# A change to a kernel

A Trainium2 kernel in Tile. Each change is traced through the code before it is run; then its result is given, and at the end why.

## The inputs

From the reference program:

~~~python
D_MODEL = 2048
BATCH = 1
SEQ = 256
DEPTH = 1
BLK = 128
EPS = 1e-6
NEG = -1e30
TINY = 1e-30
FORCE = 1e4
A_DILATIONS = (1, 4, 16)
A_WINDOWS = (128, 512, 2048)
A_GROUPS = 3
A_HEADS = 4
A_HD = 128
B_HEADS = 16
B_KV = 2
B_REP = B_HEADS // B_KV
B_HD = 64
CMP_LEN = 32
CMP_STRIDE = 16
CMP_HIDDEN = 128
SLC_LEN = 64
N_SEL = 16
WIN = 512
N_BRANCH = 2
X_HEADS = 4
X_HD = 128
N_MEM = 256
PEER_HEADS = 8
PEER_DK = 256
N_KEYS = 128
N_EXPERTS = N_KEYS * N_KEYS
PEER_TOPK = 16
PEER_V_SCALE = 0.25
A_QKV_COLS = 3 * A_GROUPS * A_HEADS * A_HD
B_Q_COLS = B_HEADS * B_HD
B_KV_COLS = 3 * 2 * B_KV * B_HD
B_GATE_COLS = B_HEADS * 3
MERGE_COLS = N_BRANCH * D_MODEL
IN_COLS = A_QKV_COLS + B_Q_COLS + B_KV_COLS + B_GATE_COLS + MERGE_COLS
SPLITS = [A_QKV_COLS, A_QKV_COLS + B_Q_COLS, A_QKV_COLS + B_Q_COLS + B_KV_COLS, A_QKV_COLS + B_Q_COLS + B_KV_COLS + B_GATE_COLS]
kernel_name = 'hybrid_dilated_nsa_peer_block'
_drawn_inputs = setup_inputs
def setup_inputs(seed: int = 0) -> dict:
    key = jax.random.key(seed)
    ks = jax.random.split(key, 25)
    L, D = DEPTH, D_MODEL
    def nrm(k, shape, scale):
        return jax.random.normal(k, shape, jnp.float32) * scale
    def gain(k, shape):
        return 1.0 + 0.01 * jax.random.normal(k, shape, jnp.float32)
    return {
        'x': nrm(ks[0], (BATCH, SEQ, D), 1.0),
        'mem': nrm(ks[1], (BATCH, N_MEM, D), 1.0),
        'norm_mix': gain(ks[2], (L, D)),
        'w_in': nrm(ks[3], (L, D, IN_COLS), D ** -0.5),
        'w_cmp_k1': nrm(ks[4], (L, CMP_LEN * B_HD, CMP_HIDDEN), (CMP_LEN * B_HD) ** -0.5),
        'w_cmp_k2': nrm(ks[5], (L, CMP_HIDDEN, B_HD), CMP_HIDDEN ** -0.5),
        'pe_cmp_k': nrm(ks[6], (L, CMP_LEN, B_HD), 0.1),
        'w_cmp_v1': nrm(ks[7], (L, CMP_LEN * B_HD, CMP_HIDDEN), (CMP_LEN * B_HD) ** -0.5),
        'w_cmp_v2': nrm(ks[8], (L, CMP_HIDDEN, B_HD), CMP_HIDDEN ** -0.5),
        'pe_cmp_v': nrm(ks[9], (L, CMP_LEN, B_HD), 0.1),
        'w_up_a': nrm(ks[10], (L, A_HEADS * A_HD, D), (A_HEADS * A_HD) ** -0.5),
        'w_up_b': nrm(ks[11], (L, B_HEADS * B_HD, D), (B_HEADS * B_HD) ** -0.5),
        'w_out': nrm(ks[12], (L, D, D), D ** -0.5),
        'norm_x': gain(ks[13], (L, D)),
        'norm_mem': gain(ks[14], (L, D)),
        'w_xq': nrm(ks[15], (L, D, X_HEADS * X_HD), D ** -0.5),
        'w_xkv': nrm(ks[16], (L, D, 2 * X_HEADS * X_HD), D ** -0.5),
        'w_xo': nrm(ks[17], (L, X_HEADS * X_HD, D), (X_HEADS * X_HD) ** -0.5),
        'norm_ffn': gain(ks[18], (L, D)),
        'w_pq': nrm(ks[19], (L, D, PEER_HEADS * PEER_DK), D ** -0.5),
        'sub_keys1': nrm(ks[20], (L, N_KEYS, PEER_DK // 2), (PEER_DK // 2) ** -0.5),
        'sub_keys2': nrm(ks[21], (L, N_KEYS, PEER_DK // 2), (PEER_DK // 2) ** -0.5),
        'expert_u': nrm(ks[22], (L, N_EXPERTS, D), D ** -0.5),
        'expert_v': nrm(ks[23], (L, N_EXPERTS, D), PEER_V_SCALE),
        'norm_final': gain(ks[24], (D,)),
    }
def setup_inputs(seed=0):
    import zlib
    import numpy as np
    out = dict(_drawn_inputs(seed))
    spreads = {}
    factors = {'norm_mix': 5.828,
     'pe_cmp_k': 8.0,
     'norm_x': 8.0,
     'norm_mem': 8.0,
     'norm_ffn': 34.336,
     'norm_final': 32.179}
    for name, (base, spread) in spreads.items():
        noise = np.random.default_rng([zlib.crc32(name.encode()), seed]).standard_normal(out[name].shape)
        drawn = base * np.exp(spread * noise) if base else spread * noise
        out[name] = __import__('jax').numpy.asarray(drawn.astype(out[name].dtype))
    for name, factor in factors.items():
        out[name] = (out[name] * factor).astype(out[name].dtype)
    return out
~~~

## The kernel

This version passes the check below. Parts that the changes do not touch are left out, as marked.

~~~python
from contextlib import ExitStack, contextmanager
import numpy as np
import concourse.bacc as _bacc
import concourse.bass as bass
import concourse.tile as tile
from concourse import mybir
from concourse.bass_utils import run_bass_kernel_spmd
F32 = mybir.dt.float32
R = mybir.dt.float32r
U32 = mybir.dt.uint32
AF = mybir.ActivationFunctionType
ALU = mybir.AluOpType
AX = mybir.AxisListType
PSUM = bass.MemoryType.PSUM
D = 2048
T = 256
KT = D // 128
EPS = 1e-6
NEG = -1e30
TINY = 1e-30
DIL = (1, 4, 16)
XSCALE = 128.0 ** -0.5
BSCALE = 0.125
A_SLOPES = [float(np.float32(2.0 ** (-8.0 * (i + 1) / 12))) for i in range(12)]
B_SLOPES = [float(np.float32(2.0 ** (-8.0 * (i + 1) / 16))) for i in range(16)]
ROW_NAMES = ("norm_mix", "norm_x", "norm_mem", "norm_ffn")
NA = 160
GROUPS = ((192, 64, 2), (160, 32, 4))
NE1 = 76
NPF = 7
GA = 4
LAG = 3
RATE = 0.415
SYNC = mybir.DependencyInfo(mybir.DependencyClass.Sync, mybir.DependencyReason.DATA)
class Ctx:
    pass
class Banks:
    def __init__(self, pool, tags):
        self.pool, self.tags, self.n = pool, tags, 0
    def tile(self, shape, dt, name):
        self.n += 1
        return self.pool.tile(shape, dt, name=name, tag=self.tags[(self.n - 1) % len(self.tags)])
def drain(gen):
    for _ in gen:
        pass
def setup(tc, I, out):
    c = Ctx()
    c.tc, c.nc, c.I, c.out = tc, tc.nc, I, out
    nc = c.nc
    c.guards = []
    def pool(name, bufs=1, space=None, side=None):
        kw = {}
        if space is not None:
            kw["space"] = space
        if side is not None:
            kw["side"] = side
        g = tc.tile_pool(name=name, bufs=bufs, **kw)
        return g, g.__enter__()
    c.pool = pool
    c.g_const, c.cp = pool("const")
    c.g_raw, c.rawp = pool("raw", 3)
    c.g_hl, c.hlp = pool("hl", 4)
    c.g_rp, c.rp = pool("rp")
    c.g_pp, c.pp = pool("ps", 1, PSUM)
# ... lines 65 to 68 left out
    c.ident = c.cp.tile([128, 128], F32, name="ident")
    nc.sync.dma_start(c.ident[:], I["cst"][:, 0:128])
    c.gains = c.cp.tile([128, 4, KT], F32, name="gains")
    nc.scalar.dma_start(c.gains[:], I["gains"])
    c.iota = c.cp.tile([128, 128], F32, name="iota")
    nc.gpsimd.dma_start(c.iota[:], I["cst"][:, 128:256])
    c.mhalf = c.cp.tile([128, 2], F32, name="mhalf")
    nc.gpsimd.memset(c.mhalf[:], -0.5)
    return c
def rpage(c, shape, name):
    tag = c.rfree.pop(0)
    t = c.rp.tile(shape, R, name=name, tag=tag)
    return t, tag
def tick(c):
    c.n_tick += c.rate
    if c.n_tick < 1:
        return
    c.n_tick -= 1
    for g in list(c.bg):
        try:
            with tc_after(c, [c.last_sub, c.last_mm, c.last_act]):
                next(g)
            return
        except StopIteration:
            c.bg.remove(g)
def pipeline(items):
    depth = max(len(i) for i in items)
    for t in range(len(items) + depth - 1):
        for s in reversed(range(depth)):
            i = t - s
            if 0 <= i < len(items) and s < len(items[i]):
                items[i][s]()
        yield
def finish_bg(c):
    while c.bg:
        drain(c.bg.pop(0))
def split_unit(c, src, cols=512, raw=None, hl=None):
    nc = c.nc
    if raw is None:
        raw = c.rawp.tile([128, 2, 512], F32, name="raw", tag="raw")
    nc.sync.dma_start(raw[:, :, :cols], src)
    res = []
    for k in range(2):
        if hl is None:
            h = c.hlp.tile([128, 512], R, name="wh")
            l = c.hlp.tile([128, 512], R, name="wl")
# ... lines 115 to 120 left out
def proj_tok(c, unit, nk, X, evac, cols=512):
    nc = c.nc
    ps = [c.pj.tile([128, 512], F32, name="pj") for _ in range(2)]
# ... lines 124 to 136 left out
    for hf in range(2):
        evac(hf, ps[hf])
def first_x(c, X):
    c.xz = c.cp.tile([128, 512], R, name="xz")
    c.nc.scalar.copy(c.xz[:, 0:256], X(0)[0].bitcast(F32))
    c.nc.scalar.activation(c.xz[:, 256:512], c.ident[:, 0:1].to_broadcast([128, 256]), AF.Copy, scale=0.0)
def proj_col(c, unit, nk, X, evac, step, pre=None, mid=None):
    nc = c.nc
    ps = [c.pj.tile([128, 2, 256], F32, name="pj") for _ in range(2)]
# ... lines 146 to 166 left out
    for i in range(2):
        evac(i, ps[i])
def sumsq(c, ss, hf, nb, x, tmp):
    nc = c.nc
    if hf == 0:
        nc.scalar.activation(tmp[:, 0, :], x, AF.Square, accum_out=ss[:, hf, nb:nb + 1])
    else:
        nc.vector.scalar_tensor_tensor(tmp[:, 1, :], x, 1.0, x, ALU.mult, ALU.mult,
                                       accum_out=ss[:, hf, nb:nb + 1])
def rstd_of(c, ss, name):
    nc = c.nc
    ms = c.cp.tile([128, 2], F32, name=name + "_ms", tag="ms", bufs=2)
    rs = c.cp.tile([128, 2], F32, name=name + "_rs", tag="rs", bufs=2)
    nc.vector.reduce_sum(ms[:], ss[:], axis=AX.X)
    nc.vector.tensor_scalar(ms[:], ms[:], 1.0 / D, EPS, ALU.mult, ALU.add)
    nc.gpsimd.tensor_tensor(rs[:], ms[:], c.mhalf[:], op=ALU.pow)
    return rs
def rstd_row(c, rs, psp, pstag, name):
    nc = c.nc
    ps = psp.tile([128, 512], F32, name=pstag)
    for hf in range(2):
        nc.tensor.matmul(ps[:, hf * 128:hf * 128 + 128], rs[:, hf:hf + 1].to_broadcast([128, 128]), c.ident[:],
                         start=True, stop=True)
    row = c.cp.tile([128, 256], F32, name=name, tag="rsrow", bufs=2)
    nc.scalar.copy(row[:], ps[:, 0:256])
    return row
@contextmanager
def tc_after(c, insts):
    with ExitStack() as st:
        for i in insts:
            st.enter_context(c.tc.issue_after(i))
        yield
def new_ss(c, name):
    return c.cp.tile([128, 2, 4], F32, name=name, tag="ss", bufs=2)
def gain_T(c, src, dst, gi, nb, psp, pstag, qs=(0, 1)):
    nc = c.nc
    for q in qs:
        ps = psp.tile([128, 2, 256], F32, name=pstag)
# ... lines 205 to 215 left out
def split_ps(c, h, l, ps):
    c.nc.scalar.copy(h, ps)
    c.nc.vector.tensor_sub(l, ps, h.bitcast(F32))
def phase1(c):
    nc, I, pool = c.nc, c.I, c.pool
# ... lines 221 to 223 left out
    def page(shape, name, dt=F32):
        p, tag = free.pop(0)
        return p.tile(shape, dt, name=name, tag=tag), (p, tag)
    scp, trp, pvp = Banks(c.pp, ["s0", "s1"]), Banks(c.pp, ["tr"]), Banks(c.pp, ["pv"])
    cst = I["cst"]
    tmp, tmp_s = page([128, 2, 512], "sqtmp")
    xs = [page([128, 2, 512], f"x{nb}") for nb in range(4)]
    for nb in range(4):
        for hf in range(2):
# ... lines 233 to 235 left out
    N = lambda kt: (nT[kt // 4][0][0][:, kt % 4, :], nT[kt // 4][1][0][:, kt % 4, :])
# ... lines 237 to 240 left out
    def x_T(nb):
        stats["last"] = gain_T(c, lambda hf: xsrc(hf, nb), N, 0, nb, turns, "tx")
    def ahead(u):
        if u in (1, 3, 5):
            x_T((u + 1) // 2)
        if u == 6:
            with tc_after(c, stats["last"]):
                for nb in range(4):
                    for hf in range(2):
                        sumsq(c, ss, hf, nb, xsrc(hf, nb), tmp)
            stats["rs"] = rstd_of(c, ss, "n0")
        if u == 7:
            stats["row"] = rstd_row(c, stats["rs"], trp, "tr", "row0")
# ... lines 254 to 257 left out
    aq, ak, av = [], [], []
    def to_cols(t, row):
        def f(i, ps):
            nc.vector.tensor_mul(t[:, 2 * i:2 * i + 2, :], ps[:], row[:, None, :].to_broadcast([128, 2, 256]))
        return f
# ... lines 263 to 266 left out
    free.extend(s for _, s in xs)
    for g in range(3):
        ak.append(page([128, 4, 256], f"ak{g}"))
    for g in range(3):
        av.append(page([128, 2, 512], f"av{g}"))
    def to_tok(t, rs):
        def f(hf, ps):
            nc.scalar.activation(t[:, hf, :], ps[:], AF.Copy, scale=rs[:, hf:hf + 1])
        return f
    mem = [page([128, 2, 512], f"mem{nb}") for nb in range(4)]
    mT = [(page([128, 4, 256], f"mh{i}", R), page([128, 4, 256], f"ml{i}", R)) for i in range(4)]
    M = lambda kt: (mT[kt // 4][0][0][:, kt % 4, :], mT[kt // 4][1][0][:, kt % 4, :])
# ... lines 279 to 284 left out
        for nb in range(4):
# ... lines 286 to 293 left out
        for nb in range(4):
# ... lines 295 to 312 left out
    free.extend(s for _, s in mem)
    attA, attB = pool("att", 2, side="right")
    ya = [page([128, 4, 256], "yah", R), page([128, 4, 256], "yal", R)]
    def item_a(hf, h, sh):
# ... lines 317 to 321 left out
        def scores():
            banks = [scp.tile([128, 2, 256], F32, name="sc") for _ in range(2)]
# ... lines 324 to 327 left out
            S = v["S"] = attB.tile([128, 4, 256], F32, name="S")
            st = v["st"] = attB.tile([128, 8], F32, name="st", bufs=4)
# ... lines 330 to 334 left out
        def exps():
            S, st = v["S"], v["st"]
            nc.scalar.activation(S[:, 0:3, :nk], S[:, 0:3, :nk], AF.Exp, bias=st[:, 1:2], scale=XSCALE,
                                 accum_out=st[:, 2:3])
            nc.vector.reciprocal(st[:, 3:4], st[:, 2:3])
        def flip():
            PT = v["PT"] = attB.tile([128, 8, 128], F32, name="PT")
            for i0 in range(0, len(pairs), 4):
                grp = pairs[i0:i0 + 4]
                tr = trp.tile([128, 4, 128], F32, name="tr")
                for i, (g, kt) in enumerate(grp):
                    nc.tensor.transpose(tr[:, i, :], v["S"][:, g, kt * 128:kt * 128 + 128], c.ident[:])
                (nc.scalar.copy if i0 else nc.vector.tensor_copy)(PT[:, i0:i0 + len(grp), :], tr[:, :len(grp), :])
        def values():
            if h == 0:
                sh["pv"] = pvp.tile([128, 4, 128], F32, name="pv")
                sh["O"] = attB.tile([128, 4, 128], F32, name="O", bufs=1)
            pv = sh["pv"]
            for i, (g, kt) in enumerate(pairs):
                nc.tensor.matmul(pv[:, h, :], v["PT"][:, i, :], av[g][0][:, kt, h * 128:h * 128 + 128],
                                 start=i == 0, stop=i == len(pairs) - 1)
            nc.scalar.activation(sh["O"][:, h, :], pv[:, h, :], AF.Copy, scale=v["st"][:, 3:4])
        def out_t():
            tr = trp.tile([128, 4, 128], F32, name="tr")
            for k in range(4):
                nc.tensor.transpose(tr[:, k, :], sh["O"][:, k, :], c.ident[:])
            split_ps(c, ya[0][0][:, :, q0:q0 + 128], ya[1][0][:, :, q0:q0 + 128], tr[:])
        return [scores, exps, flip, values] + ([out_t] if h == 3 else [])
    def attn_a():
        items = []
        for hf in range(2):
            sh = {}
            items += [item_a(hf, h, sh) for h in range(4)]
        yield from pipeline(items)
        free.extend(s for _, s in aq + ak + av)
        yield
# ... lines 371 to 378 left out
    gates = c.cp.tile([128, 2, 48], F32, name="gates")
    def ev_kv(hf, ps):
        nc.scalar.activation(vtok[:, hf, 0:256], ps[:, 0:256], AF.Copy, scale=rs0[:, hf:hf + 1])
        nc.scalar.activation(gates[:, hf, :], ps[:, 256:304], AF.Sigmoid, scale=rs0[:, hf:hf + 1])
# ... lines 383 to 385 left out
    kc = c.cp.tile([128, 32], F32, name="kc")
    vcbd = attB.tile([128, 4, 128], F32, name="vcbd", bufs=1)
    mg = []
    def compress():
# ... lines 390 to 395 left out
        perm = attB.tile([128, 128], F32, name="perm", bufs=1)
# ... lines 397 to 399 left out
        for which in range(2):
            w2s.append(attB.tile([128, 128], F32, name="w2"))
            nc.gpsimd.dma_start(w2s[-1][:], I["w2"][which])
            pes.append(attB.tile([128, 16], F32, name="pe"))
            nc.gpsimd.dma_start(pes[-1][:], I["pe"][which])
        yield
        for which in range(2):
            w1 = w1s[which]
            ps = trp.tile([128, 512], F32, name="tr")
# ... lines 409 to 422 left out
            hp = pvp.tile([128, 512], F32, name="pv")
# ... lines 424 to 428 left out
            hid = attB.tile([128, 4, 32], F32, name="hid", bufs=1)
# ... lines 430 to 448 left out
    def item_c(hf, sh):
        q0 = hf * 128
        v = {}
        def scores():
            cs = trp.tile([128, 16, 16], F32, name="tr")
            for r in range(8):
                nc.tensor.matmul(cs[:, 2 * r:2 * r + 2, :].rearrange("p a b -> p (a b)"),
                                 bq[r // 4][0][:, r % 4, q0:q0 + 128], kc[:], start=True, stop=True)
            Sc = v["Sc"] = attB.tile([128, 16, 16], F32, name="Sc", bufs=1)
            st = v["st"] = attB.tile([128, 2, 16], F32, name="cst16")
            nc.vector.scalar_tensor_tensor(Sc[:].rearrange("p a b -> p (a b)"), cs[:].rearrange("p a b -> p (a b)"),
                                           BSCALE, cmask[:, 128 + hf * 256:384 + hf * 256], ALU.mult, ALU.add)
            nc.vector.reduce_max(st[:, 0, :], Sc[:], axis=AX.X)
            nc.vector.tensor_sub(Sc[:], Sc[:], st[:, 0, :][:, :, None].to_broadcast([128, 16, 16]))
        def exps():
            Sc, st = v["Sc"], v["st"]
            nc.scalar.activation(Sc[:], Sc[:], AF.Exp)
            okc = cmask[:, 640 + hf * 16:656 + hf * 16]
            nc.vector.tensor_mul(Sc[:], Sc[:], okc[:, None, :].to_broadcast([128, 16, 16]))
            nc.vector.reduce_sum(st[:, 0, :], Sc[:], axis=AX.X)
            nc.vector.tensor_scalar_max(st[:, 0, :], st[:, 0, :], TINY)
            nc.vector.reciprocal(st[:, 1, :], st[:, 0, :])
            nc.vector.tensor_mul(st[:, 0, :].rearrange("p (r g) -> p r g", g=2),
                                 st[:, 1, :].rearrange("p (r g) -> p r g", g=2),
                                 gates[:, hf, :].rearrange("p (g r b) -> p r g b", g=2, b=3)[:, :, :, 0])
            nc.vector.tensor_mul(Sc[:], Sc[:], st[:, 0, :][:, :, None].to_broadcast([128, 16, 16]))
        def flip():
            ct = trp.tile([128, 2, 128], F32, name="tr")
            for i in range(2):
                nc.tensor.transpose(ct[:, i, :], v["Sc"][:, 8 * i:8 * i + 8, :].rearrange("p a b -> p (a b)"), c.ident[:])
            sh["PcT"] = attB.tile([128, 2, 128], F32, name="PcT")
            nc.scalar.copy(sh["PcT"][:], ct[:])
        return [scores, exps, flip]
    def item_b(hf, r, sh):
# ... lines 483 to 487 left out
        def scores():
            sc = [scp.tile([128, 2, 256], F32, name="sc") for _ in range(2)]
# ... lines 490 to 494 left out
            S = v["S"] = attB.tile([128, 4, 256], F32, name="S")
            st = v["st"] = attB.tile([128, 4, 4], F32, name="stb")
# ... lines 497 to 502 left out
        def exps():
            S, st = v["S"], v["st"]
            for j in range(4):
                e = nc.scalar.activation(S[:, j, :nk], S[:, j, :nk], AF.Exp, bias=st[:, 1, j:j + 1], scale=BSCALE,
                                         accum_out=st[:, 2, j:j + 1])
            c.last_exp = e.ins
            nc.vector.tensor_scalar_max(st[:, 2, :], st[:, 2, :], TINY)
            nc.vector.reciprocal(st[:, 3, :], st[:, 2, :])
            nc.vector.tensor_mul(st[:, 0, :].rearrange("p (a b) -> p a b", a=2),
                                 st[:, 3, :].rearrange("p (a b) -> p a b", a=2),
                                 gates[:, hf, :].rearrange("p (g r b) -> p g r b", g=2, b=3)[:, :, r, 1:3])
            nc.vector.tensor_mul(S[:, :, :nk], S[:, :, :nk], st[:, 0, :][:, :, None].to_broadcast([128, 4, nk]))
        def flip():
            PT = v["PT"] = attB.tile([128, 8, 128], F32, name="PT")
            for i0 in range(0, len(pairs), 4):
                tr = trp.tile([128, 4, 128], F32, name="tr")
                for i, (j, kt) in enumerate(pairs[i0:i0 + 4]):
                    nc.tensor.transpose(tr[:, i, :], v["S"][:, j, kt * 128:kt * 128 + 128], c.ident[:])
                (nc.scalar.copy if i0 else nc.vector.tensor_copy)(PT[:, i0:i0 + 4, :], tr[:])
        def values():
            if r % 4 == 0:
                sh["pv"] = pvp.tile([128, 4, 128], F32, name="pv")
# ... lines 525 to 536 left out
    def attn_b():
        yield from compress()
        c.rate = 0.5
        items = []
        for hf in range(2):
            sh = {}
            items.append(item_c(hf, sh))
            items += [item_b(hf, r, sh) for r in range(8)]
        yield from pipeline(items)
# ... lines 546 to 551 left out
        def ev(hf, ps, t=t):
            nc.scalar.activation(t[0][:, hf, :], ps[:], AF.Copy, scale=rs0[:, hf:hf + 1])
# ... lines 554 to 563 left out
    for nb in range(4):
        nc.gpsimd.dma_start(xr[nb][0][:], I["x"][:, nb * 512:nb * 512 + 512].rearrange("(h p) f -> p h f", p=128))
    mx = [(rpage(c, [128, 4, 256], f"mxh{i}"), rpage(c, [128, 4, 256], f"mxl{i}")) for i in range(4)]
    MX = lambda kt: (mx[kt // 4][0][0][:, kt % 4, :], mx[kt // 4][1][0][:, kt % 4, :])
    YA = lambda kt: (ya[0][0][:, kt, :], ya[1][0][:, kt, :])
    YB = lambda kt: (yb[2 * (kt // 4)][0][:, kt % 4, :], yb[2 * (kt // 4) + 1][0][:, kt % 4, :])
    def gate_ev(t):
        def f(hf, ps):
            nc.vector.tensor_mul(t[:, hf, :], t[:, hf, :], ps[:])
        return f
    def mix_T(nb):
        ga = mg[nb][0]
        for q in range(2):
            ps = trp.tile([128, 2, 256], F32, name="tr")
            for k in range(2):
                for hf in range(2):
                    o = (2 * q + k) * 128
                    nc.tensor.transpose(ps[:, k, hf * 128:hf * 128 + 128], ga[:, hf, o:o + 128], c.ident[:])
            split_ps(c, mx[nb][0][0][:, 2 * q:2 * q + 2, :], mx[nb][1][0][:, 2 * q:2 * q + 2, :], ps[:])
    for nb in range(4):
        ga, gb = mg[nb][0], mg[4 + nb][0]
# ... lines 585 to 588 left out
        for hf in range(2):
            nc.vector.tensor_add(ga[:, hf, :], ga[:, hf, :], gb[:, hf, :])
    def add_ev(t):
        def f(hf, ps):
            nc.vector.tensor_add(t[:, hf, :], t[:, hf, :], ps[:])
        return f
    xk, xk_s = page([128, 4, 256], "xk")
    def last_mix():
        yield
        mix_T(3)
# ... lines 599 to 603 left out
    free.extend(s for _, s in mg + ya + yb)
# ... lines 605 to 607 left out
    XN = lambda kt: (xn[kt // 4][0][0][:, kt % 4, :], xn[kt // 4][1][0][:, kt % 4, :])
# ... lines 609 to 611 left out
    for nb in range(4):
        proj_tok(c, lambda u, b=nb: I["w_out"][b, u], KT, MX, add_ev(xr[nb][0]))
        def x_T(nb=nb):
            gain_T(c, lambda hf: hsrc(hf, nb), XN, 1, nb, trp, "tr")
            if nb == 0:
                first_x(c, XN)
            for hf in range(2):
                sumsq(c, ssx, hf, nb, hsrc(hf, nb), tmp)
            if nb == 3:
                norm_x["rs"] = rstd_of(c, ssx, "nx")
                norm_x["row"] = rstd_row(c, norm_x["rs"], trp, "tr", "rowx")
# ... lines 623 to 626 left out
    def last_x():
        yield
        x_T()
# ... lines 630 to 638 left out
    for hf in range(2):
        q0 = hf * 128
        sc = [scp.tile([128, 2, 256], F32, name="sc") for _ in range(2)]
        for h in range(4):
            nc.tensor.matmul(sc[h // 2][:, h % 2, :], xq[:, h, q0:q0 + 128], xk[:, h, :], start=True, stop=True)
        S = attB.tile([128, 4, 256], F32, name="S")
        st = attB.tile([128, 4, 4], F32, name="stb")
# ... lines 646 to 654 left out
    for hf in range(2):
        q0 = hf * 128
        S, st = xatt[hf]
        PT = attB.tile([128, 8, 128], F32, name="PT")
        for i0 in range(2):
            tr = trp.tile([128, 4, 128], F32, name="tr")
# ... lines 661 to 664 left out
        pv = c.pj.tile([128, 4, 128], F32, name="pv")
        O = attB.tile([128, 4, 128], F32, name="O")
# ... lines 667 to 675 left out
    for hf in range(2):
        q0 = hf * 128
        tr = Banks(c.pp, [("tr", "pv")[hf]]).tile([128, 4, 128], F32, name="tr")
# ... lines 679 to 681 left out
    XO = lambda kt: (xo[0][0][:, kt, :], xo[1][0][:, kt, :])
# ... lines 683 to 686 left out
    def f_T(nb):
        gain_T(c, lambda hf: hsrc(hf, nb), c.FN, 3, nb, trp, "tr")
        if nb == 0:
            first_x(c, c.FN)
        for hf in range(2):
            sumsq(c, ssf, hf, nb, hsrc(hf, nb), tmp)
        nc.sync.dma_start(c.h3[:, nb * 512:nb * 512 + 512].rearrange("(h p) f -> p h f", p=128), xr[nb][0][:])
    def last_f():
        yield
        f_T(3)
        c.rsf = rstd_of(c, ssf, "nf")
        c.rowf = rstd_row(c, c.rsf, trp, "tr", "rowf")
    for nb in range(4):
        proj_tok(c, lambda u, b=nb: I["w_xo"][b, u], 4, XO, add_ev(xr[nb][0]))
# ... lines 701 to 703 left out
    fT += [rpage(c, [128, 2, 2, 256], f"f{i}") for i in (6, 7)]
    c.bg.append(last_f())
    c.pq0 = []
    proj_col(c, lambda u: I["w_pq"][0, u], KT, c.FN, lambda i, ps: c.pq0.append(ps), tk)
    finish_bg(c)
    attX.__exit__(None, None, None)
    for g in (c.g_p1, c.g_pr):
        g.__exit__(None, None, None)
def phase2(c):
    nc, I, pool = c.nc, c.I, c.pool
    g_s2, sp = pool("s2")
    g_ga, gap = pool("ga")
    g_w, wp = pool("wt")
    wta = wp.tile([128, NE1, NA], F32, name="wta")
    flat = wta[:].rearrange("p e n -> p (e n)")
    g_q, qp = pool("rt", side="right")
    skp = Banks(c.pp, ["s0", "s1"])
    up = Banks(c.pp, ["b0", "b1", "b2", "b3", "tr", "pv"])
    eT = [sp.tile([128, NA], F32, name=f"eT{i}") for i in range(3)]
    state = {"E": 0, "N": 0, "wtb": None, "unit": 0, "g": 0.0, "rate": RATE, "early": 0, "done": 0}
    selm = sp.tile([128, len(GROUPS), 128], F32, name="selm")
    nc.gpsimd.dma_start(selm[:], I["sel"])
    identr = qp.tile([128, 128], R, name="identr")
    nc.scalar.copy(identr[:], c.ident[:])
    sk = qp.tile([128, 2, 128], F32, name="sk")
    nc.gpsimd.dma_start(sk[:], I["sub_keys"])
    repk = qp.tile([128, sum(k for _, _, k in GROUPS), 128], F32, name="repk")
    nc.gpsimd.dma_start(repk[:], I["rep"])
    grp = []
    o = 0
    for gi, (t0, n, k) in enumerate(GROUPS):
        cc = 128 // k
        grp.append({"t0": t0, "n": n, "k": k, "cc": cc, "sum": selm[:, gi, :],
                    "rep": [repk[:, o + j, :] for j in range(k)],
                    "idx": sp.tile([128, cc], U32, name=f"idx{gi}"), "gate": sp.tile([128, cc], F32, name=f"gate{gi}"),
                    "a": sp.tile([128, cc], F32, name=f"a{gi}"), "rs": sp.tile([128, 1], F32, name=f"rs{gi}")})
        o += k
    v = qp.tile([128, 2, 16, 16], F32, name="v")
    ix = qp.tile([128, 2, 16, 16], U32, name="ix")
    ixk = qp.tile([128, 2, 16, 16], U32, name="ixk")
    key = qp.tile([128, 16], U32, name="key")
    nc.vector.tensor_scalar_mul(key[:], c.iota[:, 0:16], 128.0)
    vs = qp.tile([128, 2, 8, 16], F32, name="vs")
    ci = qp.tile([128, 2, 8, 16], U32, name="ci")
    cands = {}
    def top16(vals, idx, src, tmp):
        nc.vector.max(vals[:, 0:8], src)
        nc.vector.max_index(idx[:, 0:8], vals[:, 0:8], src)
        nc.vector.match_replace(tmp, vals[:, 0:8], src, -3.0e38)
        nc.vector.max(vals[:, 8:16], tmp)
        nc.vector.max_index(idx[:, 8:16], vals[:, 8:16], tmp)
    efs = [qp.tile([128, 4, 128], F32, name=f"ef{hf}") for hf in range(2)]
    def route(b, hf, sb):
        for j in range(4):
            a = 4 * b + j
            tmp = qp.tile([128, 256], F32, name="tmp", bufs=2)
            top16(v[:, hf, a, :], ix[:, hf, a, :], sb[:, j, :], tmp[:, 0:128])
            if j % 2:
                h = a // 2
                cand = qp.tile([128, 16, 16], F32, name=f"cand{hf}", bufs=2)
                nc.gpsimd.tensor_tensor(cand[:], v[:, hf, 2 * h, :][:, :, None].to_broadcast([128, 16, 16]),
                                        v[:, hf, 2 * h + 1, :][:, None, :].to_broadcast([128, 16, 16]), op=ALU.add)
                cands[h, hf] = cand
            yield
        nc.vector.tensor_tensor(ixk[:, hf, 4 * b:4 * b + 4, :], ix[:, hf, 4 * b:4 * b + 4, :],
                                key[:, None, :].to_broadcast([128, 4, 16]), op=ALU.bitwise_or)
        for h in (2 * b, 2 * b + 1):
            tmp = qp.tile([128, 256], F32, name="tmp", bufs=2)
            top16(vs[:, hf, h, :], ci[:, hf, h, :], cands.pop((h, hf))[:].rearrange("p a b -> p (a b)"), tmp[:])
            yield
        cif = ci[:, hf, 2 * b:2 * b + 2, :].rearrange("p b c -> p (b c)")
        for s in range(2):
            at = qp.tile([128, 2, 16], U32, name="at", bufs=2)
            nc.vector.tensor_scalar(at[:].rearrange("p b c -> p (b c)"), cif, (240, 15)[s], (3, 7)[s],
                                    ALU.bitwise_and, ALU.logical_shift_left)
            eq = qp.tile([128, 2, 16, 16], U32, name="eq", bufs=1)
# ... lines 780 to 783 left out
            nc.vector.tensor_reduce(efs[hf][:, s, b * 32:b * 32 + 32], eq[:].rearrange("p k c j -> p (k c) j"),
                                    axis=AX.X, op=ALU.min)
            yield
    def gates(hf, hs):
        n = hs.stop - hs.start
        gs = qp.tile([128, 2, 8], F32, name="gs")
        g3 = efs[hf][:, 2, 16 * hs.start:16 * hs.stop].rearrange("p (a c) -> p a c", c=16)
        v3 = vs[:, hf, hs, :]
        nc.vector.tensor_sub(g3, v3, v3[:, :, 0:1].to_broadcast([128, n, 16]))
        yield
        yield
        nc.scalar.activation(g3, g3, AF.Exp)
        yield
        nc.vector.reduce_sum(gs[:, 0, 0:n], g3, axis=AX.X)
        nc.vector.reciprocal(gs[:, 1, 0:n], gs[:, 0, 0:n])
        nc.vector.tensor_mul(g3, g3, gs[:, 1, 0:n][:, :, None].to_broadcast([128, n, 16]))
    def give(b):
        ef = efs[1]
        sl = slice(32 * b, 32 * b + 32)
        nc.vector.scalar_tensor_tensor(ef[:, 3, sl], ef[:, 0, sl], 128.0, ef[:, 1, sl], ALU.mult, ALU.add)
        yield from gates(1, slice(2 * b, 2 * b + 2))
        for _ in range(LAG):
            yield
        for g in grp:
            k, w = g["k"], 32 // g["k"]
            ps = skp.tile([128, 2, w], F32, name="sc")
            for j in range(k):
                nc.tensor.matmul(ps[:], g["rep"][j], ef[:, 2:4, 32 * b + j * w:32 * b + j * w + w],
                                 start=j == 0, stop=j == k - 1)
            nc.scalar.copy(g["gate"][:, b * w:b * w + w], ps[:, 0, :])
            nc.vector.tensor_copy(g["idx"][:, b * w:b * w + w], ps[:, 1, :])
            if b == 0:
                pr = skp.tile([128, 1], F32, name="sc")
                for j in range(k):
                    nc.tensor.matmul(pr[:], g["rep"][j], c.rsf[:, 1:2], start=j == 0, stop=j == k - 1)
                nc.scalar.copy(g["rs"][:], pr[:])
        yield
    def turned(hf):
        na = min(128, NA - 128 * hf)
        for i in range(3):
            ps = skp.tile([128, 128], F32, name="sc")
            nc.tensor.transpose(ps[:], efs[hf][:, i, :], c.ident[:])
            nc.scalar.copy(eT[i][:, hf * 128:hf * 128 + na], ps[:, 0:na])
    def paced(ins):
        c.tc.add_manual_dep(ins.ins, c.last_sub.name, SYNC, reason="pace")
    def rows():
        gn = gap.tile([128, D], F32, name="ga", tag="ga", bufs=GA)
        for g in grp:
            x = g["x"] = gap.tile([128, D], F32, name="gx", tag="gx", bufs=2)
            for k in range(g["k"]):
                paced(nc.gpsimd.dma_start(x[k * g["n"]:(k + 1) * g["n"], :], c.h3[g["t0"]:g["t0"] + g["n"], :]))
        paced(nc.gpsimd.dma_start(gn[:], I["norm_ffn"].to_broadcast([128, D])))
        def norm():
            for g in grp:
                nc.vector.scalar_tensor_tensor(g["x"][:], g["x"][:], g["rs"][:], gn[:], ALU.mult, ALU.mult)
        return norm
    def fetch(g, i, table, use):
        t = gap.tile([128, D], F32, name="ga", tag="ga", bufs=GA)
        paced(nc.gpsimd.indirect_dma_start(out=t[:], out_offset=None, in_=table,
                                           in_offset=bass.IndirectOffsetOnAxis(ap=g["idx"][:, i:i + 1], axis=0)))
        return lambda: use(g, i, t)
    def dot(g, i, t):
        nc.vector.scalar_tensor_tensor(t[:], t[:], 1.0, g["x"][:], ALU.mult, ALU.mult, accum_out=g["a"][:, i:i + 1])
        if i == g["cc"] - 1:
            nc.scalar.activation(g["a"][:], g["a"][:], AF.Gelu_apprx_tanh)
            nc.vector.tensor_mul(g["a"][:], g["a"][:], g["gate"][:])
    def add(g, i, t):
        if i == 0:
            g["acc"] = gap.tile([128, D], F32, name="acc", tag="gx", bufs=2)[:]
            nc.vector.tensor_scalar_mul(g["acc"], t[:], g["a"][:, 0:1])
        else:
            nc.vector.scalar_tensor_tensor(g["acc"], t[:], g["a"][:, i:i + 1], g["acc"], ALU.mult, ALU.add)
    steps = [rows]
    for b in range(4):
        for g in grp:
            steps += [lambda g=g, i=i: fetch(g, i, I["ur"], dot) for i in range(b * g["cc"] // 4, (b + 1) * g["cc"] // 4)]
    for g in grp:
        steps += [lambda g=g, i=i: fetch(g, i, I["vr"], add) for i in range(g["cc"])]
    steps.insert(len(steps) - grp[1]["cc"] + 8, lambda: fold(grp[0]))
    def fold(g):
        for nb in range(4):
            z = c.pp.tile([128, 512], F32, name="zf", tag=state["spare"][nb % 2])
            r = share_sums(g, z, nb)
            x = state["hres"][nb][r, 1, :]
            nc.vector.tensor_add(x, x, z[r, :])
        return lambda: None
    def share_sums(g, z, nb):
        r = slice(g["t0"] - 128, g["t0"] - 128 + g["n"])
        nc.tensor.matmul(z[r, :], g["sum"][:, r], g["acc"][:, nb * 512:nb * 512 + 512], start=True, stop=True,
                         skip_group_check=True)
        return r
    def gathered():
        wait = []
        for st in steps:
            wait.append(st())
            if len(wait) == GA:
                wait.pop(0)()
            yield
        for w in wait:
            w()
    gq = []
    gather = gathered()
    def gtick():
        state["unit"] += 1
        if not gq:
            return
        if state["unit"] == 256:
            state["rate"] = (len(steps) - state["done"] - state["early"] - 1) / 250
        state["g"] += state["rate"]
        while state["g"] >= 1 and gq:
            state["g"] -= 1
            drainstep()
    def drainstep():
        state["done"] += 1
        try:
            next(gq[0])
        except StopIteration:
            gq.pop(0)
    def spread():
        g_q.__exit__(None, None, None)
        state["g2"], wbp = pool("wtb", side="right")
        wtb = state["wtb"] = wbp.tile([128, 128 - NE1, NA], F32, name="wtb")
        c.rate, c.n_tick = (NA // 4 + 1) / (236 - state["unit"]), 0
        for n0 in range(0, NA, 4):
            gp = skp.tile([128, 4, 128], F32, name="gp")
            for j in range(4):
                n = n0 + j
                oh1 = sp.tile([128, 128], F32, name="oh1", bufs=6)
                oh2 = sp.tile([128, 128], F32, name="oh2", bufs=6)
# ... lines 913 to 934 left out
    def tk():
        state["pq"] = state.get("pq", 0) + 1
        if state["pq"] % 6 == 0 and len(ahead) < NPF:
            i = len(ahead)
            nc.sync.dma_start(pf[i], I["u"][i // 8, i % 8])
            ahead.append(pf[i])
        tick(c)
        if "from" in state and state["pq"] - state["from"] >= 4 and state["early"] < grp[0]["cc"] // 4:
            state["from"] = state["pq"]
            early()
    def early():
        state["early"] = state.get("early", 0) + 1
        next(gather)
    def last():
        yield from gates(0, slice(0, 8))
        for _ in range(LAG):
            yield
        turned(0)
        turned(1)
        yield
        yield from spread()
    for b in range(4):
        qt = qp.tile([128, 4, 256], F32, name="qt", bufs=1)
# ... lines 958 to 963 left out
        def scores(b=b, qt=qt):
            if b == 0:
                next(gather)
            sb = [page(1024 * NPF + 512 * b, 512).rearrange("p (a b) -> p a b", a=4),
                  qp.tile([128, 4, 128], F32, name="sb", bufs=2)]
            for hf in (1, 0):
                ps = skp.tile([128, 4, 128], F32, name="sc")
# ... lines 971 to 986 left out
        if b == 0:
            for k0 in range(0, KT, 3):
                n = min(3, KT - k0)
                ps = skp.tile([128, 3, NA], F32, name="sc")
# ... lines 991 to 996 left out
    xr = [c.rp.tile([128, 6, NA], F32, name=f"xr{i}", tag=f"rp{i}") for i in range(3)]
    raws = Banks(None, [(c.rawp, "raw")] * 3 + [(c.rp, f"rp{i}") for i in range(3, 8)]
)
    def load(src):
        raws.n += 1
        p, tag = raws.tags[(raws.n - 1) % len(raws.tags)]
        t = p.tile([128, 2, 512], F32, name="raw", tag=tag)
        nc.sync.dma_start(t[:], src)
        return t
# ... lines 1006 to 1009 left out
    for b in range(32):
        e0 = 4 * b
        ps = [up.tile([128, 512], F32, name="up") for _ in range(4)]
# ... lines 1013 to 1027 left out
        for j in range(4):
            e = e0 + j
            wt = wta[:, e, :] if e < NE1 else state["wtb"][:, e - NE1, :]
            if Nd:
                gl = sp.tile([128, NA], F32, name="gl", bufs=5)
# ... lines 1033 to 1040 left out
    yt = [c.pp.tile([128, 512], F32, name=f"y_{t}", tag=t) for t in tags]
# ... lines 1042 to 1045 left out
    def mm(e, d, raw):
        wt = wta[:, e, :] if e < NE1 else state["wtb"][:, e - NE1, :]
        o = yt[d // 3][:, d % 3 * NA:d % 3 * NA + NA]
        c.last_mm = c.last_sub = nc.tensor.matmul(o, raw[:, d // 4 % 2, d % 4 * 128:d % 4 * 128 + 128], wt,
                                      start=e == 0 and d % 3 == 0, stop=e == 127, skip_group_check=True).ins
    kept = {}
    for e in range(128):
        for u in range(2):
            raw = load(I["v"][e, u])
            for d in range(8 * u, 8 * u + 8):
                if e < 126:
                    mm(e, d, raw)
                else:
                    kept[e, d] = raw
            gtick()
        if e == 44:
            for nb in range(4):
                nc.gpsimd.dma_start(hres[nb], c.h3[:, nb * 512:nb * 512 + 512].rearrange("(h p) f -> p h f", p=128))
            for i in range(2):
                nc.gpsimd.dma_start(gb[i], I["norm_final"][:, i * 1024:i * 1024 + 1024].to_broadcast([128, 1024])
                                    .rearrange("p (a b) -> p a b", a=2))
    while gq:
        drainstep()
    ysb = [c.hlp.tile([128, 512], F32, name="ysb", tag="wh") for i in range(4)]
    ysb += [c.hlp.tile([128, 512], F32, name="ysb", tag="wl") for i in range(2)]
    sq = c.rawp.tile([128, 2, 512], F32, name="sq", tag="raw")
    fin = c.cp.tile([128, 2, 8], F32, name="fin")
    ss, rs = [fin[:, hf, 0:4] for hf in range(2)], [fin[:, hf, 5:6] for hf in range(2)]
    n1 = NA - 128
    def close(i):
        ds = range(3 * i, min(3 * i + 3, KT))
        for d in ds:
            for e in (126, 127):
                mm(e, d, kept[e, d])
        w = len(ds) * NA
        (nc.scalar.copy if i % 2 else nc.vector.tensor_copy)(ysb[i][:, 0:w], yt[i][:, 0:w])
    def turn(nb):
        zt = (spare, tags[0:2], tags[2:4], spare)[nb]
        z = [c.pp.tile([128, 512], F32, name=f"z{h}", tag=zt[h]) for h in range(2)]
        y = [ysb[d // 3][:, d % 3 * NA:d % 3 * NA + NA] for d in range(4 * nb, 4 * nb + 4)]
        for i in range(4):
            nc.tensor.transpose(z[0][:, i * 128:i * 128 + 128], y[i][:, 0:128], c.ident[:])
        for i in range(4):
            nc.tensor.matmul(z[1][0:n1, i * 128:i * 128 + 128], y[i][:, 128:NA], c.ident[:], start=i == 0, stop=True,
                             skip_group_check=True)
        share_sums(grp[1], z[1], nb)
        for hf in range(2):
            x = hres[nb][:, hf, :]
            n = 128 if hf == 0 else GROUPS[0][0] - 128
            nc.vector.tensor_add(x[0:n], x[0:n], z[hf][0:n, :])
            nc.scalar.activation(sq[:, hf, :], x, AF.Square, accum_out=ss[hf][:, nb:nb + 1])
    def stat(hf):
        ms = fin[:, hf, 4:5]
        nc.vector.reduce_sum(ms, ss[hf], axis=AX.X)
        nc.vector.tensor_scalar(ms, ms, 1.0 / D, EPS, ALU.mult, ALU.add)
        nc.gpsimd.tensor_tensor(rs[hf], ms, c.mhalf[:, 0:1], op=ALU.pow)
    def norm(hf, nb):
        x = hres[nb][:, hf, :]
        if nb == 0:
            nc.scalar.activation(x, x, AF.Copy, scale=rs[hf])
            nc.gpsimd.tensor_mul(x, x, gb[0][:, 0, :])
        else:
            nc.vector.scalar_tensor_tensor(x, x, rs[hf], gb[nb // 2][:, nb % 2, :], ALU.mult, ALU.mult)
    def store(hf, nb):
        nc.sync.dma_start(c.out[0, hf * 128:hf * 128 + 128, nb * 512:nb * 512 + 512], hres[nb][:, hf, :])
# ... lines 1111 to 1120 left out
    for hf in range(2):
        stat(hf)
    for hf in range(2):
        for nb in (0, 1, 2, 3):
            norm(hf, nb)
    for hf in range(2):
        for nb in (1, 2, 3, 0):
# ... lines 1128 to 1130 left out
def build(tc, I, out):
    c = setup(tc, I, out)
    g_dr, dr = c.pool("dr", 1, bass.MemoryType.DRAM)
    c.h3 = dr.tile([256, 2048], F32, name="h3")
    phase1(c)
    phase2(c)
    for g in (g_dr, c.g_pp, c.g_rp, c.g_hl, c.g_raw, c.g_const):
        g.__exit__(None, None, None)
def units(w, nb, cols=512):
    k = w.shape[0]
    return np.ascontiguousarray(w.reshape(k // 256, 2, 128, nb, cols).transpose(3, 0, 2, 1, 4))
def constants():
    cst = np.zeros((128, 1958), np.float32)
    cst[:, 0:128] = np.eye(128)
    cst[:, 128:256] = np.arange(128)[None, :]
    row = np.arange(128)
    cst[:, 256:384] = ((row[:, None] // 16) % 2) == (row[None, :] // 64)
    diff = 128 + row[:, None] - np.arange(256)[None, :]
    for i, dil in enumerate(DIL):
        ok = (diff >= 0) & (diff % dil == 0) & (diff // dil <= 128)
        cst[:, 384 + 256 * i:640 + 256 * i] = np.where(ok, diff, -NEG)
    cst[:, 1152:1408] = np.where(diff >= 0, diff, -NEG)
    for hf in range(2):
        dist = (hf * 128 + row)[:, None] - (16 * np.arange(16)[None, :] + 31)
        ok = (dist >= 0) & (np.arange(16)[None, :] < 15)
        slopes = np.array(B_SLOPES, np.float32).reshape(2, 8).T.reshape(16)
        bias = np.where(ok[:, None, :], -slopes[None, :, None] * dist[:, None, :].astype(np.float32), NEG)
        cst[:, 1408 + 256 * hf:1664 + 256 * hf] = bias.reshape(128, 256)
        cst[:, 1920 + 16 * hf:1936 + 16 * hf] = ok
    cst[:, 1956:1958] = (row[:, None] // 64) == np.arange(2)[None, :]
    cst[:, 1952:1956] = (row[:, None] // 32) == np.arange(4)[None, :]
    return cst
def selections():
    row = np.arange(128)
    sums, rep = [], []
    for t0, n, k in GROUPS:
        sums.append((row[:, None] % n) + t0 - 128 == row[None, :])
        rep += [(row[:, None] == t0 - 128 + row[None, :] % n) & (row[None, :] // n == j) for j in range(k)]
    return [np.stack(a, 1).astype(np.float32) for a in (sums, rep)]
def pack(inp):
    f = lambda n: np.asarray(inp[n])
    a = {"cst": constants()}
    a["x"] = np.ascontiguousarray(f("x")[0])
    a["mem"] = np.ascontiguousarray(f("mem")[0])
    a["gains"] = np.ascontiguousarray(np.stack([f(n)[0].reshape(KT, 128) for n in ROW_NAMES]).transpose(2, 0, 1))
    w = f("w_in")[0]
    qb = w[:, 4608:5632].reshape(D, 2, 8, 64).transpose(0, 2, 1, 3).reshape(D, 1024)
    kv = w[:, 5632:6400].reshape(D, 6, 128)
    a["w_in"] = units(np.concatenate([w[:, :4608], qb, kv[:, 0], kv[:, 1], kv[:, 2], kv[:, 4], w[:, 6448:]], 1), 20)
    a["w_in304"] = units(np.concatenate([kv[:, 3], kv[:, 5], w[:, 6400:6448]], 1), 1, 304)[0]
    w1 = np.stack([f("w_cmp_k1")[0], f("w_cmp_v1")[0]]).reshape(2, 16, 128, 128)
    a["w1"] = np.ascontiguousarray(w1.transpose(0, 2, 1, 3))
    w2 = np.stack([f("w_cmp_k2")[0], f("w_cmp_v2")[0]])
    a["w2"] = np.ascontiguousarray(np.concatenate([w2, w2], 2))
    pe = np.stack([f("pe_cmp_k")[0], f("pe_cmp_v")[0]]).reshape(2, 16, 128)
    a["pe"] = np.ascontiguousarray(pe.transpose(0, 2, 1))
    a["w_up_a"] = units(f("w_up_a")[0], 4)
    a["w_up_b"] = units(f("w_up_b")[0].reshape(2, 8, 64, D).transpose(1, 0, 2, 3).reshape(1024, D), 4)
    a["w_out"] = units(f("w_out")[0], 4)
    a["w_xq"] = units(f("w_xq")[0], 1)
    a["w_xkv"] = units(f("w_xkv")[0], 2)
    a["w_xo"] = units(f("w_xo")[0], 4)
    a["w_pq"] = units(f("w_pq")[0], 4)
    a["sub_keys"] = np.ascontiguousarray(np.stack([f("sub_keys1")[0], f("sub_keys2")[0]]).transpose(2, 0, 1))
    u = f("expert_u")[0].reshape(128, 32, 4, 8, 2, 128)
    a["u"] = np.ascontiguousarray(u.transpose(1, 3, 5, 4, 2, 0)).reshape(32, 8, 128, 2, 512)
    v = f("expert_v")[0].reshape(128, 128, 2, 2, 512)
    a["v"] = np.ascontiguousarray(v.transpose(1, 2, 0, 3, 4))
    a["ur"] = f("expert_u")[0]
    a["vr"] = f("expert_v")[0]
    a["norm_ffn"] = np.ascontiguousarray(f("norm_ffn"))
    a["sel"], a["rep"] = selections()
    a["norm_final"] = np.ascontiguousarray(f("norm_final")[None, :])
    return a
def kernel(**inputs):
    nc = _bacc.Bacc("TRN2", target_bir_lowering=False, num_devices=1)
    arrays = pack(inputs)
    I = {k: nc.dram_tensor(f"in_{k}_dram", v.shape, mybir.dt.from_np(v.dtype), kind="ExternalInput").ap()
         for k, v in arrays.items()}
    out = nc.dram_tensor("out_0_dram", [1, T, D], F32, kind="ExternalOutput").ap()
    with tile.TileContext(nc) as tc:
        build(tc, I, out)
    r = run_bass_kernel_spmd(nc, [{f"in_{k}_dram": v for k, v in arrays.items()}], core_ids=[0])
    return r.results[0]["out_0_dram"]
~~~

## The check

Each version is built for the chip and then run in the instruction-level simulator with its race detector on. The run must end, and the outputs must be finite and agree with the reference within bounds. A version can fail by a data race, a semaphore race, a deadlock, NaN or inf, wrong values, a read of memory that it has not written, or a refusal by the build. The simulator fills memory that was never written with NaN and refuses most reads of bytes that still belong to an earlier tile. Tile gives a tile its slot at its first write; tiles of one tag take their slots in the order in which the code first writes them, while other ready work may be reordered; a deadlock over slots is found when the kernel is built.

## Change 1, to the kernel above

~~~diff
--- before.py
+++ after.py
@@ -24,13 +24,14 @@
 A_SLOPES = [float(np.float32(2.0 ** (-8.0 * (i + 1) / 12))) for i in range(12)]
 B_SLOPES = [float(np.float32(2.0 ** (-8.0 * (i + 1) / 16))) for i in range(16)]
 ROW_NAMES = ("norm_mix", "norm_x", "norm_mem", "norm_ffn")
-NA = 160
+NA = 156
 GROUPS = ((192, 64, 2), (160, 32, 4))
+FOUR = 156
 NE1 = 76
 NPF = 7
 GA = 4
 LAG = 3
-RATE = 0.415
+RATE = 0.395
 SYNC = mybir.DependencyInfo(mybir.DependencyClass.Sync, mybir.DependencyReason.DATA)
 class Ctx:
     pass
@@ -721,13 +722,13 @@
     up = Banks(c.pp, ["b0", "b1", "b2", "b3", "tr", "pv"])
     eT = [sp.tile([128, NA], F32, name=f"eT{i}") for i in range(3)]
     state = {"E": 0, "N": 0, "wtb": None, "unit": 0, "g": 0.0, "rate": RATE, "early": 0, "done": 0}
-    selm = sp.tile([128, len(GROUPS), 128], F32, name="selm")
+    selm = sp.tile([128, len(GROUPS) + 1, 128], F32, name="selm")
     nc.gpsimd.dma_start(selm[:], I["sel"])
     identr = qp.tile([128, 128], R, name="identr")
     nc.scalar.copy(identr[:], c.ident[:])
     sk = qp.tile([128, 2, 128], F32, name="sk")
     nc.gpsimd.dma_start(sk[:], I["sub_keys"])
-    repk = qp.tile([128, sum(k for _, _, k in GROUPS), 128], F32, name="repk")
+    repk = qp.tile([128, sum(k for _, _, k in GROUPS) + 1, 128], F32, name="repk")
     nc.gpsimd.dma_start(repk[:], I["rep"])
     grp = []
     o = 0
@@ -738,6 +739,11 @@
                     "idx": sp.tile([128, cc], U32, name=f"idx{gi}"), "gate": sp.tile([128, cc], F32, name=f"gate{gi}"),
                     "a": sp.tile([128, cc], F32, name=f"a{gi}"), "rs": sp.tile([128, 1], F32, name=f"rs{gi}")})
         o += k
+    four = {"t0": 128, "n": 32, "cc": 4, "sum": selm[:, len(GROUPS), :], "rep": repk[:, o, :],
+            "mask": qp.tile([128, 32], F32, name="mask4"), "idx": sp.tile([128, 4], U32, name="idx4"),
+            "gate": sp.tile([128, 4], F32, name="gate4"), "a": sp.tile([128, 4], F32, name="a4"),
+            "part": sp.tile([128, 4, 4], F32, name="part4"), "rs": sp.tile([128, 1], F32, name="rs4")}
+    nc.vector.reduce_sum(four["mask"][:], c.ident[:].rearrange("p (t a) -> p a t", t=4), axis=AX.X)
     v = qp.tile([128, 2, 16, 16], F32, name="v")
     ix = qp.tile([128, 2, 16, 16], U32, name="ix")
     ixk = qp.tile([128, 2, 16, 16], U32, name="ixk")
@@ -817,6 +823,17 @@
                 for j in range(k):
                     nc.tensor.matmul(pr[:], g["rep"][j], c.rsf[:, 1:2], start=j == 0, stop=j == k - 1)
                 nc.scalar.copy(g["rs"][:], pr[:])
+        g = four
+        ps = skp.tile([128, 3, 32], F32, name="sc")
+        nc.tensor.matmul(ps[:, 0:2, :], g["rep"], ef[:, 2:4, sl], start=True, stop=True)
+        own = qp.tile([128, 256], F32, name="tmp", bufs=2)[:, 0:64].rearrange("p (a b) -> p a b", a=2)
+        nc.vector.tensor_mul(own, ps[:, 0:2, :], g["mask"][:, None, :].to_broadcast([128, 2, 32]))
+        nc.vector.reduce_sum(g["gate"][:, b:b + 1], own[:, 0, :], axis=AX.X)
+        nc.vector.reduce_sum(own[:, 0, 0:1], own[:, 1, :], axis=AX.X)
+        nc.vector.tensor_copy(g["idx"][:, b:b + 1], own[:, 0, 0:1])
+        if b == 0:
+            nc.tensor.matmul(ps[:, 2, 0:1], g["rep"], c.rsf[:, 1:2], start=True, stop=True)
+            nc.scalar.copy(g["rs"][:], ps[:, 2, 0:1])
         yield
     def turned(hf):
         na = min(128, NA - 128 * hf)
@@ -837,6 +854,36 @@
             for g in grp:
                 nc.vector.scalar_tensor_tensor(g["x"][:], g["x"][:], g["rs"][:], gn[:], ALU.mult, ALU.mult)
         return norm
+    def four_rows():
+        gn = gap.tile([128, D], F32, name="ga", tag="ga", bufs=GA)
+        four["x"] = [c.hlp.tile([128, 512], F32, name="x4", tag="wh") for _ in range(4)]
+        for q in range(4):
+            for k in range(4):
+                paced(nc.gpsimd.dma_start(four["x"][q][32 * k:32 * k + 32, :],
+                                          c.h3[FOUR + k:FOUR + k + 1, q * 512:q * 512 + 512].to_broadcast([32, 512])))
+        paced(nc.gpsimd.dma_start(gn[:], I["norm_ffn"].to_broadcast([128, D])))
+        def norm():
+            for q in range(4):
+                x = four["x"][q]
+                nc.vector.scalar_tensor_tensor(x[:], x[:], four["rs"][:], gn[:, q * 512:q * 512 + 512], ALU.mult, ALU.mult)
+        return norm
+    def four_dot(g, i, t):
+        for q in range(4):
+            s = t[:, q * 512:q * 512 + 512]
+            nc.vector.scalar_tensor_tensor(s, s, 1.0, g["x"][q][:], ALU.mult, ALU.mult, accum_out=g["part"][:, i, q:q + 1])
+        if i == 3:
+            nc.vector.reduce_sum(g["a"][:], g["part"][:], axis=AX.X)
+            nc.scalar.activation(g["a"][:], g["a"][:], AF.Gelu_apprx_tanh)
+            nc.vector.tensor_mul(g["a"][:], g["a"][:], g["gate"][:])
+    def four_add(g, i, t):
+        if i == 0:
+            g["acc"] = [c.hlp.tile([128, 512], F32, name="acc4", tag="wl") for _ in range(4)]
+        for q in range(4):
+            s, acc = t[:, q * 512:q * 512 + 512], g["acc"][q][:]
+            if i == 0:
+                nc.vector.tensor_scalar_mul(acc, s, g["a"][:, 0:1])
+            else:
+                nc.vector.scalar_tensor_tensor(acc, s, g["a"][:, i:i + 1], acc, ALU.mult, ALU.add)
     def fetch(g, i, table, use):
         t = gap.tile([128, D], F32, name="ga", tag="ga", bufs=GA)
         paced(nc.gpsimd.indirect_dma_start(out=t[:], out_offset=None, in_=table,
@@ -857,8 +904,13 @@
     for b in range(4):
         for g in grp:
             steps += [lambda g=g, i=i: fetch(g, i, I["ur"], dot) for i in range(b * g["cc"] // 4, (b + 1) * g["cc"] // 4)]
-    for g in grp:
-        steps += [lambda g=g, i=i: fetch(g, i, I["vr"], add) for i in range(g["cc"])]
+    steps.append(four_rows)
+    steps += [lambda i=i: fetch(four, i, I["ur"], four_dot) for i in range(4)]
+    steps += [lambda i=i: fetch(grp[0], i, I["vr"], add) for i in range(8)]
+    steps += [lambda i=i: fetch(four, i, I["vr"], four_add) for i in range(4)]
+    steps += [lambda i=i: fetch(grp[0], i, I["vr"], add) for i in range(8, grp[0]["cc"])]
+    steps += [lambda i=i: fetch(grp[1], i, I["vr"], add) for i in range(grp[1]["cc"])]
+    steps.insert(len(steps) - grp[1]["cc"] + 4, lambda: fold(four))
     steps.insert(len(steps) - grp[1]["cc"] + 8, lambda: fold(grp[0]))
     def fold(g):
         for nb in range(4):
@@ -869,8 +921,9 @@
         return lambda: None
     def share_sums(g, z, nb):
         r = slice(g["t0"] - 128, g["t0"] - 128 + g["n"])
-        nc.tensor.matmul(z[r, :], g["sum"][:, r], g["acc"][:, nb * 512:nb * 512 + 512], start=True, stop=True,
-                         skip_group_check=True)
+        a = g["acc"]
+        nc.tensor.matmul(z[r, :], g["sum"][:, r], a[nb][:] if isinstance(a, list) else a[:, nb * 512:nb * 512 + 512],
+                         start=True, stop=True, skip_group_check=True)
         return r
     def gathered():
         wait = []
@@ -1166,6 +1219,9 @@
     for t0, n, k in GROUPS:
         sums.append((row[:, None] % n) + t0 - 128 == row[None, :])
         rep += [(row[:, None] == t0 - 128 + row[None, :] % n) & (row[None, :] // n == j) for j in range(k)]
+    four = FOUR - 128 + row // 32
+    sums.append(four[:, None] == row[None, :])
+    rep.append(row[:, None] == four[None, :])
     return [np.stack(a, 1).astype(np.float32) for a in (sums, rep)]
 def pack(inp):
     f = lambda n: np.asarray(inp[n])
~~~

### Trace

1. The hunks, in order.
- Constants: `NA` 160→156, new `FOUR = 156`, `RATE` 0.415→0.395. `NA` sets the widths of `wta`, `wtb`, `eT`, `xr`, `gl`, `yt`, `ysb` slices and `n1`.
- `selm` and `repk` each grow by one 128-column page; they are fed by `I["sel"]` and `I["rep"]`.
- The dict `four` is new: `mask4` in `qp`, and `idx4`, `gate4`, `a4`, `part4`, `rs4` in `sp`.
- `give` adds a matmul into an `skp` bank, VectorE reductions through a `tmp` slot, and `rs4`.
- `four_rows`, `four_dot`, `four_add` are new: tags `ga`, `wh`, `wl`.
- `steps` is reordered, with `fold(four)` inserted.
- `share_sums` accepts a list as accumulator.
- `selections` appends one page to each array.

2. Constants. Dense experts now cover tokens 0..155. `GROUPS` still covers 192..255 and 160..191, and `four` covers 156..159. Token coverage is 156+4+32+64 = 256, so every token is served. Group `four` needs 4 × 128 = 512 pairs, which is 4 columns of 128 partitions.

3. Dense widths. In `turned(1)`, `na = min(128, 28) = 28`, and `eT[128:156]` receives `ps[:, 0:28]`. `spread` runs `range(0, 156, 4)`: n0 = 0, ..., 76, ..., 152, 39 whole trips. `mm` uses `d % 3 * 156`, whose last end is 468 ≤ 512. `close` copies up to 468 columns into `ysb`.
`flat` shrinks to 76 × 156 = 11856 elements; the offsets passed in the printed `page` calls end at 1024·7 + 512·3 + 512 = 9216. The remaining page calls are in left out lines.

4. Selection arrays. `four[row] = 28 + row // 32`. The sums page is 1 where column = 28 + row//32, so only columns 28..31 are nonzero. The rep page is 1 where row = 28 + col//32, so output partition p receives token 128+28+p//32. `sums` has 3 pages and `rep` has 2+4+1 = 7; `selm` has 3 and `repk` 7. In the dict, `o` has reached 6, so `repk[:, o, :]` is the last page. Shapes and indices agree.

5. `mask4`. `c.ident[:].rearrange("p (t a) -> p a t", t=4)` summed over t gives 1 where p % 32 = a. Partition 32k+a picks pair a of the block for token k. The tile is written by this reduce before `give` reads it.

6. `give`. For b = 0, `ps` [128,3,32] is 384 bytes in one bank. The matmul writes `ps[:, 0:2, :]` from `ef[:, 2:4, 0:32]`: row 2 is the gate, row 3 the expert index, both already produced, since `gates` runs first. `tensor_mul` has one PSUM input (`ps`) and one SBUF input (the mask), legal for VectorE.
The sum into `gate[:, b:b+1]` reads `own[:, 0, :]`; only afterwards is `own[:, 0, 0:1]` overwritten with the index, which Tile orders by its dependency tracking. Indices below 16384 are exact in fp32.
Does the later start on `ps[:, 2, 0:1]` spoil rows 0 and 1? The Trainium skill's PSUM page says that `first_mm` clears bits and not data, and nothing accumulates there any more. Trips b = 1, 2, 3 take slices 32..127. This closes.

7. `four_rows`. `wh` has four slots from `hlp` with `bufs` 4; four `x4` tiles fill them. Each is filled in four 32-partition DMAs, k = 0..3, from `c.h3[156+k]`, covering all 128 rows. `rs4` holds the token's rstd by partition. `norm` waits in the list like any other use. The split of left out users of `wh` in phase 2 is unseen.
The final `ysb` tiles take four `wh` and two `wl` slots; `x4` is last read by `four_dot` and `acc4` by `fold(four)`, both emitted before `while gq: drainstep()` ends. No cycle of slots is visible.

8. `four_dot` and `four_add`. The four `accum_out` columns `part[:, i, q]` are all written for i = 0..3 before the reduce at i = 3, giving `a` [128,4]. The accumulator at i = 0 is a plain multiply, a first write of all 512 columns per q. The accumulation scalars are [128,1].

9. Steps. The count before folds is 1 + 96 + 1 + 4 + 8 + 4 + 56 + 32 = 202. `fold(four)` goes in at 202−32+4 = 174; then `fold(grp[0])` at 203−32+8 = 179. The vr fetches of `four` are at 110..113, so with four pending uses `four_add` is finished well before 174. The folds need `hres`, loaded at e = 44. With 30 steps left at about 0.4 per unit, the fold comes some 75 units before the end of the 256-unit second pass, after unit 90 of it.

10. `fold(four)`. `share_sums` gives r = 0..32 and uses `g["sum"][:, 0:32]`, a full 32-column stationary operand, so all of `z[0:32]` is written. The add puts zeros on 0..27 and the sums on 28..31 (tokens 156..159). The tile reads only `z[r, :]`. This is sound.

11. Unchanged code depending on `NA`: `turn`. Now `n1 = NA - 128 = 28`. For nb = 0, the four matmuls write `z[1][0:n1, i * 128:i * 128 + 128]` from `y[i][:, 128:NA]`, so partitions 0..27. `share_sums(grp[1], z[1], nb)` has r = slice(160−128, 160−128+32) = 32..63. Nothing else writes `z[1]`.
The reader for hf = 1 has `n = 128 if hf == 0 else GROUPS[0][0] - 128`, which is 64, and does `nc.vector.tensor_add(x[0:n], x[0:n], z[hf][0:n, :])`. It reads partitions 0..63.
Who writes 28..31? Before, `n1` was 32 and closed the gap to 32. After the change no instruction of this tile writes those four partitions. The function `turn` is printed whole and the diff leaves it alone.

12. Could the matmul touch them anyway? The Trainium skill's PSUM page says that on the inactive partitions of a written quadrant the bit is set and the data is untouched. So 28..31 keep what the bank held before: for nb = 0 and 3 a spare bank last used by `zf`, for nb = 1 and 2 the finished `y_` banks, which wrote all partitions. These bytes belong to earlier tiles, and the read of them is refused. If allowed, tokens 156..159 would get stale sums added, giving wrong values. This holds for all four nb, on every schedule.

13. The remaining places. The hf = 0 add reads 128 rows, and the transposes of `y[i][:, 0:128]` write all 128. `stat` and `norm` only carry the fault further. Pool growth is small.

14. Weighing. The new group itself traces cleanly. The certain fault is `turn`: rows 28..31 of `z[1]` are read but written by no one under that tile. The forecast is a refused read of stale PSUM bytes; wrong values would be only the second consequence.

Verdict before the run: it reads memory that it has not written, or goes out of bounds (chance of passing: 4 in 100).

### Result

The version read memory that it had not written, or went out of bounds.

~~~text
RuntimeError: Attempt to read data for psum tensor z1_18126 (id: 461) accessed memory that's potentially conflicting with
  - zf_17117 (line 917, 
~~~

## Trying a fix

Steps 11 and 12 already found this fault: `z1_18126` is the `z1` tile of `turn`, and `zf_17117`, created at line 917, is the earlier tile from `fold` whose bytes still fill partitions 28..31. The message is cut after that line number.

~~~diff
--- before.py
+++ after.py
@@ -1145,6 +1145,7 @@
         for hf in range(2):
             x = hres[nb][:, hf, :]
-            n = 128 if hf == 0 else GROUPS[0][0] - 128
-            nc.vector.tensor_add(x[0:n], x[0:n], z[hf][0:n, :])
+            parts = [slice(0, 128)] if hf == 0 else [slice(0, n1), slice(GROUPS[1][0] - 128, GROUPS[0][0] - 128)]
+            for r in parts:
+                nc.vector.tensor_add(x[r], x[r], z[hf][r, :])
             nc.scalar.activation(sq[:, hf, :], x, AF.Square, accum_out=ss[hf][:, nb:nb + 1])
     def stat(hf):
~~~

The second half now adds partitions 0..27 and 32..63, exactly what the four matmuls and `share_sums` write. Rows 28..31 of `hres` need nothing more, because `fold(four)` has already added their expert sums there. Both starts, 0 and 32, are quadrant starts, and no tile or bank is added. The remaining risk is a wrong value in the new group that the refused read hid; its indices, mask and fold order recount cleanly. Chance of passing: 88 in 100.

The patched version passed the check.

The run confirms the two-part add and, under the simulator, the new group with its gathers and folds; no chip ran the patched version. It cures the fault: rows 28 to 31 are left out of a sum in which they have no part. The cost is one more VectorE add for each of the four `turn` calls, and no part of the change is given up. No second place of this kind shows in the printed lines.

## Why change 1 failed

The deciding rule comes from the stated check: most reads of bytes that still belong to an earlier tile are refused, and this `tensor_add` makes such a read. In the passing kernel `n1` was 32, so the matmuls' rows met those of `share_sums` at 32 and the one add over 64 rows read only written ones.

A chip would give wrong values (not run): the Trainium skill's PSUM page says data on inactive partitions of a written quadrant stays untouched, so the stale rows would be added to tokens 156 to 159.

The trace in hindsight. The forecast was right. Step 11 decided it, by setting the written rows against the extent of the read.

Step 12 is false in one part: "for nb = 0 and 3 a spare bank last used by `zf`". By `zt`, both of those turns take the second tag of `spare` for `z[1]`, so whichever comes second follows the earlier turn's `z1` in that bank, which wrote nothing on partitions 28 to 31; only the first can follow `zf` directly. The finding is unaffected.

The other recounted numbers hold: 202 steps, folds at 174 and 179, and vr fetches of `four` at 110 to 113.

Step 7 left unseen users of `wh` open. The patched version, differing only in this read, passed, which settles that doubt and the new group's selection, gather and fold for the simulator.

To carry over. When a count that sets what is written changes, such as `NA`, list for each tile the partitions its instructions write and compare them with every read whose extent comes from a different constant, here `GROUPS[0][0] - 128`.
